# A change to a kernel

A Trainium2 kernel in raw Bass. Each change is traced through the code before it is run; then its result is given, and at the end why.

## The inputs

From the reference program:

~~~python
D_MODEL = 2048
BATCH = 1
SEQ = 256
DEPTH = 1
DEC_BATCH = 8
DEC_SEQ = 1
PAST_LEN = 2048
PAGE_SIZE = 128
A_HEADS = 12
A_HD = 64
A_W = A_HEADS * A_HD
BRANCHES = ((128, 1), (512, 4), (2048, 16))
MAX_WIN = max(w for w, _ in BRANCHES)
A_SCALE = A_HD ** -0.5
NUM_BUCKETS = 32
MAX_DISTANCE = MAX_WIN
POOL_WINDOWS = (2, 4, 8, 16)
POOL_G = len(POOL_WINDOWS)
POOL_W = D_MODEL - A_W
POOL_C = POOL_W // POOL_G
POOL_HIST = max(POOL_WINDOWS) - 1
IN_W = 3 * A_W + POOL_W
N_MEM = 256
X_HEADS = 4
X_HD = 128
X_W = X_HEADS * X_HD
X_SCALE = X_HD ** -0.5
N_GROUPS = 4
E_PER_GROUP = 8
N_EXPERTS = N_GROUPS * E_PER_GROUP
TOP_K = 2
D_EXPERT = 512
MOE_BLOCK = 128
EPS = 1e-6
kernel_name = "hymba_dilated_pool_hmoe_step"
~~~

The reference program's inputs, by name, type and shape:

~~~text
x_prompt: float32 [1, 256, 2048]
x_sample: float32 [8, 1, 2048]
cache_win_k: float32 [1, 8, 2048, 12, 64]
cache_win_v: float32 [1, 8, 2048, 12, 64]
state_pool: float32 [1, 8, 15, 1280]
cache_mem_k: float32 [1, 8, 256, 4, 128]
cache_mem_v: float32 [1, 8, 256, 4, 128]
mem_prompt: float32 [1, 256, 2048]
rel_bias: float32 [32, 12]
norm_mix_g: float32 [1, 2048]
w_in: float32 [1, 2048, 3584]
q_norm_g: float32 [1, 64]
k_norm_g: float32 [1, 64]
pool_w: float32 [1, 4, 320, 320]
pool_scale: float32 [1, 1280]
w_out: float32 [1, 2048, 2048]
norm_cross_g: float32 [1, 2048]
norm_mem_g: float32 [1, 2048]
w_cq: float32 [1, 2048, 512]
w_ck: float32 [1, 2048, 512]
w_cv: float32 [1, 2048, 512]
cq_norm_g: float32 [1, 128]
ck_norm_g: float32 [1, 128]
w_co: float32 [1, 512, 2048]
norm_ffn_g: float32 [1, 2048]
w_rg: float32 [1, 2048, 4]
b_rg: float32 [1, 4]
w_re: float32 [1, 2048, 32]
b_re: float32 [1, 32]
w_e_gate: float32 [1, 32, 2048, 512]
w_e_up: float32 [1, 32, 2048, 512]
w_e_down: float32 [1, 32, 512, 2048]
~~~

## The kernel

This version passes the check below. Parts that the changes do not touch are left out, as marked.

~~~python
from contextlib import ExitStack
import math
import numpy as np
import concourse.bass as bass
from concourse import mybir
F32 = mybir.dt.float32
I32 = mybir.dt.int32
U32 = mybir.dt.uint32
ALU = mybir.AluOpType
ACT = mybir.ActivationFunctionType
AX = mybir.AxisListType
P = 128
D = 2048
KT = D // P
SEQ = 256
PT = SEQ // P
NB = 8
TOK = SEQ + NB
H, HD = 12, 64
AW = H * HD
POOL_WINDOWS = (2, 4, 8, 16)
PG, PC = 4, 320
PW = PG * PC
# ... lines 24 to 26 left out
WB = 2048
NM = 256
# ... lines 29 to 31 left out
NE = NG * EG
DE = 512
EPS = 1e-6
NEG = -1e30
BLK = 32
# ... lines 37 to 42 stand in the diff
    exact = NBUCKET // 2
    ratio = np.log(np.maximum(n, 1) / exact) / np.log(MAXD / exact)
    large = np.minimum(exact + (ratio * (NBUCKET - exact)).astype(np.int64), NBUCKET - 1)
    return np.where(n < exact, n, large)
def bias_columns(dist):
    dist = np.asarray(dist)
    out = np.zeros((NBUCKET + 1, len(dist)), np.float32)
    for c, d in enumerate(dist):
        mult = sum(1 for w, s in BRANCHES if 0 <= d <= w and d % s == 0)
# ... lines 52 to 61 left out
VG = 3
VC = AW // VG
PAIRS = H // 2
UT = PW // P
PAD = 16
UW = PAD + TOK
UC = PAD + SEQ
# ... lines 69 to 75 stand in the diff
for _k, _w in CONST_W.items():
    CONST_AT[_k] = (_at, _at + _w)
    _at += _w
CONST_N = _at
def constants():
    c = np.zeros((P, CONST_N), np.float32)
    def part(name):
# ... lines 83 to 89 stand in the diff
    m[:, NE:2 * NE] = BLK * np.arange(NE)
    m[:, 2 * NE:2 * NE + 3] = 1.0
    m[NB:, 2 * NE + 2] = 0.0
    m[:, 2 * NE + 3:2 * NE + 3 + OVB] = np.arange(OVB)
    m[:, 2 * NE + 3 + OVB:] = np.arange(BLK)
    for g, lo, n in CORR:
        part("corr")[:, lo:lo + n] = POOL_WINDOWS[g] / (1.0 + np.arange(n))
    ps = part("pools").reshape(P, PG, NB)
# ... lines 98 to 100 left out
    for g in range(VG):
        for b in range(NB):
            for hh in range(4):
                part("hmask")[32 * g + 4 * b + hh, HD * hh:HD * hh + HD] = 1.0
                part("sel")[32 * g + 4 * b + hh, NB * g + b] = 1.0
# ... lines 106 to 118 stand in the diff
    return [i for i, x in enumerate(order) if x == name][j] + 1
def hybrid_decoder_layer(nc, a):
    with ExitStack() as ctx:
        def sem(name):
# ... lines 123 to 129 stand in the diff
        hreg = sb("hreg", [P, KT * TOK])
        Z = sb("Z", [P, 12576])
        qkm = sb("qkm", [P, 4096])
        ident = sb("ident", [P, P])
        tri = sb("tri", [P, P])
# ... lines 135 to 137 left out
        moec = sb("moec", [P, 2 * NE + 3 + OVB + BLK])
        poolsc = sb("poolsc", [P, PG, NB])
        corr = sb("corr", [P, NCORR])
        sel = sb("sel", [P, VG * NB])
        gT = sb("gT", [P, NGAIN])
# ... lines 143 to 145 left out
        st = sb("st", [P, 160])
# ... lines 147 to 151 left out
        ov_i = sb("ov_i", [1, OVB + 1], I32)
        hT = hreg[:].rearrange("p (k t) -> p k t", k=KT)
        slot2 = ring[:, 2, :]
        xraw = Z[:, 0:3 * D].rearrange("p (t n) -> p t n", t=3)
        memr = Z[:, 3 * D:5 * D].rearrange("p (t n) -> p t n", t=2)
        grow = Z[0:NGAIN, 10240:10368]
        dg = Z[:, 10368:10752].rearrange("p (t n) -> p t n", t=3)
        hmT = slot2[:, 0:KT * NM].rearrange("p (k t) -> p k t", k=KT)
# ... lines 160 to 169 stand in the diff
        sq = qkm[:, 1536:1536 + 2 * AW]
        mkT = qkm[:, H * SEQ:].rearrange("p (h m) -> p h m", h=XH)
        mv = Z[:, 9728:10752].rearrange("p (t n) -> p t n", t=2)
        mk = Z[:, 10752:11776].rearrange("p (t n) -> p t n", t=2)
        msq = Z[:, 11776:12288]
        z = Z[:, 0:9 * AW].rearrange("p (t n) -> p t n", t=3)
        qkT = qkm[:, 0:H * SEQ].rearrange("p (a h t) -> p a h t", a=2, h=PAIRS)
# ... lines 177 to 193 left out
        hmask = qkm[:, 0:VC]
        masked = s_in[:].rearrange("p a b c -> p (a b c)")[:, 0:VC]
        CK, CV, IN0 = 0, 1, 2
        POOLW = IN0 + NCH
        WOUT = POOLW + 1
        CQ, CO = WOUT + 4, WOUT + 5
# ... lines 200 to 245 left out
        down1 = [r.rearrange("p (k n) -> p k n", k=2) for r in (qkm[:, :], hreg[:, 0:4096])]
        pb = [ctx.enter_context(nc.psum_tensor(f"pb{i}", [P, 512], F32)) for i in range(8)]
        VB, AB = pb[0:4], pb[4:8]
        ident_landed, memg_landed = sem("ident_landed"), sem("memg_landed")
        first_landed, const_landed = sem("first_landed"), sem("const_landed")
        ck_landed = [sem(f"ck_landed{i}") for i in range(4)]
# ... lines 252 to 257 stand in the diff
        squared, mean_ready, root_ready = sem("squared"), sem("mean_ready"), sem("root_ready")
        scales_ready, diag_ready = sem("scales_ready"), sem("diag_ready")
        h_ready = sem("h_ready")
        zeros_ready, pads_ready = sem("zeros_ready"), sem("pads_ready")
        brow_stored, bias_landed = sem("brow_stored"), sem("bias_landed")
# ... lines 263 to 275 left out
        wq_scaled = sem("wq_scaled")
# ... lines 277 to 302 left out
        def cc(name, p=P):
            lo, hi = CONST_AT[name]
            return cdr[0:p, lo:hi]
# ... lines 306 to 322 stand in the diff
                eng.wait_ge(a_filled, a_at("u", 4 * (i - IN0 - 4) + 1))
            elif i == POOLW:
                eng.wait_ge(a_filled, a_at("map", UT - 1))
            elif i < CQ:
                eng.wait_ge(v_filled, v_at("out", 4 * (i - WOUT) + 3))
            elif i == CQ:
                eng.wait_ge(v_filled, v_at("cq", 3))
            else:
                eng.wait_ge(co_filled, KT)
        def key_ready(eng, b):
            eng.wait_ge(key_landed[b % 2], 80 * (b // 2 + 1))
        def val_ready(eng, b):
            eng.wait_ge(val_landed[b % 3], 64 * (b // 3 + 1))
        block = ctx.enter_context(nc.Block())
        @block.sync
        def _(sp):
            def big(i):
                if i >= 2:
                    piece_used(sp, i - 2)
                dst = wk(i)
                if IN0 <= i < POOLW:
                    n = i - IN0
                    src = a["w_in"][0][:, 512 * n:512 * n + 512].rearrange("(k p) n -> p k n", p=P)
                elif i == POOLW:
                    dst, src = pw, a["pool_w"][0].rearrange("g c d -> (g c) d").rearrange("(k p) d -> p k d", p=P)
                elif WOUT <= i < CQ:
                    n = i - WOUT
                    src = a["w_out"][0][:, 512 * n:512 * n + 512].rearrange("(k p) n -> p k n", p=P)
                else:
                    src = a[{CV: "w_cv", CQ: "w_cq", CO: "w_co"}[i]][0]
# ... lines 353 to 359 stand in the diff
            for j in range(4):
                sp.dma_start(wk(CK)[:, 4 * j:4 * j + 4], wck[:, 4 * j:4 * j + 4]).then_inc(ck_landed[j], 16)
            for t in range(2):
                sp.dma_start(xraw[:, t], a["x_prompt"][0, P * t:P * t + P]).then_inc(x_landed[t], 16)
            sp.dma_start(xraw[0:NB, 2], a["x_sample"][:, 0]).then_inc(x_landed[2], 16)
            big(CV)
            for w, lo, n in (("w_rg", 0, NG), ("w_re", NG, NE)):
                sp.dma_start(wr[:, :, lo:lo + n], a[w][0].rearrange("(k p) n -> p k n", p=P)).then_inc(router_landed, 16)
# ... lines 368 to 380 stand in the diff
            for i in range(IN0 + 2, IN0 + 5):
                big(i)
            sp.wait_ge(qk_normed, 1)
# ... lines 384 to 389 left out
            big(IN0 + 5)
            sp.wait_ge(a_freed, a_at("sin", 4))
            sp.wait_ge(v_freed, v_at("in", 4))
            for dst, src in ((a["win_v_prompt"][0, 0].rearrange("(t p) h e -> p t (h e)", p=P), z[:, 0:2, 2 * AW:3 * AW]),
                             (a["win_v_sample"][0, :, WB - 1].rearrange("b h e -> b (h e)"), z[0:NB, 2, 2 * AW:3 * AW])):
                sp.dma_start(dst, src).then_inc(rows_stored, 16)
# ... lines 396 to 398 left out
            sp.wait_ge(v_filled, v_at("score", 11))
            sp.dma_start(hmask, cc("hmask")).then_inc(hmask_landed, 16)
            big(WOUT)
            sp.wait_ge(a_freed, a_at("uout", 3))
# ... lines 403 to 408 left out
            def gate_up(i, e, half):
                for m in range(2):
                    w = a[("w_e_gate", "w_e_up")[m]][0]
                    src = w[e] if isinstance(i, int) else w[bass.ds(e, 1)].rearrange("o k n -> (o k) n")
# ... lines 413 to 415 left out
            def down(i, e):
                src = a["w_e_down"][0][e] if isinstance(i, int) else a["w_e_down"][0][bass.ds(e, 1)].rearrange("o k n -> (o k) n")
# ... lines 418 to 428 left out
            sp.wait_ge(v_filled, v_at("xsscore"))
            down(0, 0)
            sp.wait_ge(a_filled, a_at("xval", 3))
# ... lines 432 to 443 left out
            for q in range(2):
                for m in range(2):
                    src = a[("w_e_gate", "w_e_up")[m]][0][NE - 1].rearrange("(p k) n -> p k n", k=KT)
# ... lines 447 to 451 left out
            for q in range(4):
                c, f = slice(1024 * (q // 2), 1024 * (q // 2) + 1024), slice(2 * (q % 2), 2 * (q % 2) + 2)
                sp.dma_start(slot2.rearrange("p (k n) -> p k n", k=4)[:, f, c], w[:, f, c]).then_inc(last_landed[q], 16)
# ... lines 455 to 471 left out
        def _(pool):
# ... lines 473 to 478 left out
            def key_rows(b):
# ... lines 480 to 483 left out
                pool.dma_start(qrep[:, b % 2], qs_dram[b:b + 1, :].to_broadcast([P, AW])).then_inc(key_landed[b % 2], 16)
            def value_rows(b):
                if b >= 3:
                    pool.wait_ge(vals_used, b - 2)
                window_rows(1, b, vbuf[b % 3], val_landed[b % 3], z[b:b + 1, 2, 2 * AW:3 * AW])
            def memory_rows(kv, b, buf, landed):
# ... lines 490 to 496 stand in the diff
            for i in range(4):
                pool.dma_start(rbs[0:NBUCKET, i, 0:H], a["rel_bias"]).then_inc(const_landed, 16)
            for i, g in enumerate(("q_norm_g", "k_norm_g")):
                pool.dma_start(gqk[:, i, :], a[g].to_broadcast([P, HD])).then_inc(const_landed, 16)
            pool.dma_start(gck[:, 0, :], a["ck_norm_g"].to_broadcast([P, XD])).then_inc(const_landed, 16)
            pool.dma_start(b36[:, 0:NG], a["b_rg"].to_broadcast([P, NG])).then_inc(const_landed, 16)
# ... lines 503 to 510 left out
            pool.wait_ge(a_freed, a_at("sin", 4))
# ... lines 512 to 514 left out
            pool.wait_ge(v_filled, v_at("score", 11))
# ... lines 516 to 519 left out
            pool.wait_ge(v_freed, v_at("svals"))
# ... lines 521 to 524 left out
            pool.wait_ge(a_filled, a_at("map", UT - 1))
            pool.wait_ge(rows_stored, 6 * 16)
            for b in range(2, NB):
                pool.wait_ge(a_filled, a_at("kT", 2 * b - 3))
# ... lines 529 to 531 left out
            pool.wait_ge(v_filled, v_at("out", KT - 1))
            memory_rows(1, 7, xv[7], xv_landed)
        @block.tensor
        def _(pe):
            nv = na = 0
            mm = nc.tensor.matmul
            turn = nc.tensor.transpose
            def vbank(name):
                nonlocal nv
                if nv >= 4:
                    pe.wait_ge(v_freed, nv - 3)
                assert nv >= len(V_ORDER) or V_ORDER[nv] == name, (nv, name, V_ORDER[nv])
                nv += 1
                return VB[(nv - 1) % 4]
            def abank(name):
                nonlocal na
                if na >= 4:
                    pe.wait_ge(a_freed, na - 3)
                assert A_ORDER[na] == name, (na, name, A_ORDER[na])
                na += 1
                return AB[(na - 1) % 4]
            def all_emptied():
                pe.wait_ge(v_freed, nv)
                pe.wait_ge(a_freed, na)
            def project(xt, w, tile, bk, filled, n=512):
                for k in range(KT):
                    last = mm(bk[:, 0:n], xt[:, k, tile * P:tile * P + P], w[:, k, 0:n], start=(k == 0), stop=(k == KT - 1))
                last.then_inc(filled, 1)
            def project_sample(w, bk, n):
# ... lines 561 to 564 left out
                last.then_inc(a_filled, 1)
# ... lines 566 to 568 left out
            for j in range(8):
                bk = vbank("mem")
                for i in range(2):
                    for t in range(2):
                        last = turn(bk[:, NM * i + P * t:NM * i + P * t + P], memr[:, t, 2 * j + i:D:KT], ident[:])
                last.then_inc(v_filled, 1)
            pe.wait_ge(first_landed, 16 * N_FIRST)
            turn(vbank("gains")[:, 0:NGAIN], grow, ident[0:NGAIN, 0:NGAIN]).then_inc(v_filled, 1)
            def memory_keys(tile, bk, filled):
                for k in range(KT):
                    if k % 4 == 0:
                        pe.wait_ge(ck_landed[k // 4], 16)
                    if k % 2 == 0:
                        pe.wait_ge(v_freed, v_at("mem", k // 2))
                    last = mm(bk[:, :], hmT[:, k, tile * P:tile * P + P], wk(CK)[:, k, :], start=(k == 0), stop=(k == KT - 1))
# ... lines 584 to 596 stand in the diff
            mm(bk[0:H, 0:384], rb[0:33], ohp[0:33, :], start=True, stop=True).then_inc(v_filled, 1)
            bk = vbank("bias")
            mm(bk[:, 0:NDEC], rbs[0:33].rearrange("p i h -> p (i h)"), ohs[0:33, :], start=True, stop=True)\
                .then_inc(v_filled, 1)
            pe.wait_ge(diag_ready, 1)
            bk = vbank("scale")
            for t in range(3):
# ... lines 604 to 611 stand in the diff
                bk = abank("mk")
                for j in range(2):
                    for t in range(2):
                        last = turn(bk[:, P * (2 * j + t):P * (2 * j + t) + P],
                                    mk[:, t, P * (2 * pair + j):P * (2 * pair + j) + P], ident[:])
                last.then_inc(a_filled, 1)
            pe.wait_ge(h_ready, KT)
            for n in range(5):
                width = 512 if n < 4 else 256
                piece_landed(pe, IN0 + n)
# ... lines 622 to 632 stand in the diff
                    piece_landed(pe, IN0 + 4 + c // 4)
                w = wk(IN0 + 4 + c // 4)[:, :, P * (c % 4):P * (c % 4) + P]
                bk = abank("u")
                for k in range(KT):
                    last = mm(bk[:, 0:TOK], w[:, k, :], hT[:, k, :], start=(k == 0), stop=(k == KT - 1))
                last.then_inc(a_filled, 1)
            def channel_rows(first, end):
                pe.wait_ge(a_freed, a_at("u", end - 1))
                bk = abank("uout")
                for j in range(first, end):
                    last = turn(bk[0:32, P * (j - first):P * (j - first) + P], uT[:, j, UW - 32:UW], ident[:])
                last.then_inc(a_filled, 1)
            def turn_queries_keys():
                pe.wait_ge(qk_normed, 3)
                for s in range(2):
                    for pair in range(0, PAIRS, 2):
# ... lines 649 to 653 left out
                        last.then_inc(a_filled, 1)
            def score(p):
                if p == 0:
                    pe.wait_ge(a_freed, a_at("qk", 5))
                banks = [vbank("score"), vbank("score")]
                for lo, rows, n in ((0, slice(0, P), P), (P, slice(P, SEQ), SEQ)):
                    for i in range(2):
                        r = slice(64 * i, 64 * i + 64)
                        last = mm(banks[i][:, lo:lo + n], qkT[r, 0, p, rows], qkT[r, 1, p, 0:n], start=True, stop=True)
                        if lo:
                            last.then_inc(v_filled, 1)
            def turn_probs(p):
                pe.wait_ge(probs_ready, p + 1)
                for i in range(2):
# ... lines 668 to 670 left out
                    last.then_inc(a_filled, 1)
            def value(p):
                pe.wait_ge(a_freed, a_at("turn", 2 * p + 1))
# ... lines 674 to 678 left out
                last.then_inc(a_filled, 1)
# ... lines 680 to 704 left out
            channels(7)
            value(4)
            turn_probs(5)
            pe.wait_ge(keys_used, NB)
            for hf in range(2):
                bk = vbank("sscore")
                for t, n in enumerate(DEC_ROWS):
# ... lines 712 to 717 stand in the diff
                pe.wait_ge(s_probs, hf + 1)
                bk = abank("sturn")
                for t, n in enumerate(DEC_ROWS):
                    last = turn(bk[0:n, P * t:P * t + P], psm[:, hf, DEC_OFF[t]:DEC_OFF[t] + n], ident[:])
                last.then_inc(a_filled, 1)
            GROUP = [[(0, 0, P), (1, 0, P), (2, 0, 64)], [(2, 64, 64), (3, 0, P), (4, 0, P)],
                     [(5, 0, P), (6, 0, P), (7, 0, 64)], [(7, 64, 64), (8, 0, P), (9, 0, P)]]
            pe.wait_ge(state_landed, 16)
            bk = vbank("state")
            for g in range(PG):
                for j, r, n in GROUP[g]:
# ... lines 729 to 735 stand in the diff
                parts = []
                lo = kt * P
                while lo < kt * P + P:
                    g, d = lo // PC, lo % PC
# ... lines 740 to 747 left out
                last.then_inc(a_filled, 1)
            sv = vbank("svals")
            def sample_values(b):
# ... lines 751 to 755 left out
                last.then_inc(vals_used if b < NB - 1 else v_filled, 1)
            pe.wait_ge(a_freed, a_at("sturn", 1))
            sample_values(0)
            channel_rows(8, 10)
            piece_landed(pe, POOLW)
            kt = 0
            for b in range(1, NB):
                for _ in range(2 if b in (3, 4, 6) else 1):
                    pool_map(kt)
# ... lines 765 to 775 stand in the diff
                w = wk(WOUT + o // 4)[:, :, P * (o % 4):P * (o % 4) + P]
                bk = vbank("out")
# ... lines 778 to 783 stand in the diff
                last.then_inc(v_filled, 1)
                b, t = o // 2, o % 2
                if t == 0:
                    pe.wait_ge(xk_landed[b % 2], 16 * (b // 2 + 1))
                bk = abank("kT")
# ... lines 789 to 798 stand in the diff
                if KT - 1 in ks:
                    last.then_inc(v_filled, 1)
            def query_sum(h):
                bk = abank("qsum")
                pe.wait_ge(acc_done, KT - 1)
                mm(bk[:, 0:TOK], ones[:], SUMS[0][0], start=True, stop=False)
                pe.wait_ge(squared, SQ_CQ + h + 1)
                mm(bk[:, 0:TOK], ones[:], sqq[h % 2], start=False, stop=True).then_inc(a_filled, 1)
            def cross_score(h, bk=None):
# ... lines 808 to 811 left out
                last.then_inc(v_filled, 1)
            def cross_turn(h):
# ... lines 814 to 819 left out
                last.then_inc(a_filled, 1)
            def cross_value(h):
                pe.wait_ge(a_freed, a_at("xturn", h))
# ... lines 823 to 826 left out
                last.then_inc(a_filled, 1)
# ... lines 828 to 845 left out
            pe.wait_ge(a_freed, a_at("kT", KT - 1))
# ... lines 847 to 850 left out
            last.then_inc(v_filled, 1)
# ... lines 852 to 857 left out
            last.then_inc(a_filled, 1)
            cross_turn(3)
            cross_value(2)
            pe.wait_ge(a_freed, a_at("xsturn"))
# ... lines 862 to 868 left out
            last.then_inc(a_filled, 1)
            cross_value(3)
            pe.wait_ge(a_freed, a_at("xsvals"))
            turn(abank("xsturned")[:, 0:P], osb, ident[:]).then_inc(a_filled, 1)
# ... lines 873 to 908 left out
            last.then_inc(v_filled, 1)
# ... lines 910 to 914 left out
            last.then_inc(v_filled, 1)
# ... lines 916 to 924 left out
            mm(bk[:, 0:96], tri[:], pairs, start=False, stop=True).then_inc(v_filled, 1)
# ... lines 926 to 978 left out
            def expert(i, last_of_all=False):
# ... lines 980 to 1000 left out
                nc.tensor.transpose(pb[2][:, 0:P], hid, ident[:]).then_inc(hidT_filled, 1)
# ... lines 1002 to 1028 left out
            mm(pb[1][:, 0:NE], ones[0:NE, :], over_cols, start=True, stop=True).then_inc(over_filled, 1)
# ... lines 1030 to 1064 left out
        def _(act):
            na = nroot = nsq = 0
            copy = nc.scalar.copy
            def filled(name):
                nonlocal na
                assert A_ORDER[na] == name, (na, name, A_ORDER[na])
                na += 1
                act.wait_ge(a_filled, na)
                return AB[(na - 1) % 4]
            def freed(ins):
                ins.then_inc(a_freed, 1)
            parts = 0
            def cache_part(n=1):
                nonlocal parts
                for _ in range(n):
                    b, kv, q = parts // 8, parts // 4 % 2, parts % 4
                    parts += 1
                    src = a[("cache_win_k", "cache_win_v")[kv]][0, b, 1:WB].rearrange("s h e -> s (h e)")
                    dst = a[("win_k_sample", "win_v_sample")[kv]][0, b, 0:WB - 1].rearrange("s h e -> s (h e)")
                    if q == 3:
                        act.dma_start(dst[2032:WB - 1], src[2032:WB - 1]).then_inc(copied, 16)
# ... lines 1086 to 1088 left out
            def square(out, src, **kw):
                nonlocal nsq
                nsq += 1
                nc.scalar.activation(out, src, ACT.Square, **kw).then_inc(squared, 1)
            def roots(src, dst):
# ... lines 1094 to 1096 left out
                nc.scalar.activation(dst, src, ACT.Sqrt).then_inc(root_ready, 1)
# ... lines 1098 to 1100 left out
            act.dma_start(ident[:], cc("ident")).then_inc(ident_landed, 16)
            act.dma_start(gT[:, KT:2 * KT], a["norm_mem_g"][0].rearrange("(p k) -> p k", k=KT)).then_inc(memg_landed, 16)
            for i, g in enumerate(("norm_mix_g", "norm_mem_g", "norm_cross_g", "norm_ffn_g")):
                act.dma_start(grow[KT * i:KT * i + KT], a[g][0].rearrange("(k p) -> k p", p=P)).then_inc(first_landed, 16)
            act.dma_start(grow[4 * KT:4 * KT + UT], a["pool_scale"][0].rearrange("(k p) -> k p", p=P)).then_inc(first_landed, 16)
            act.dma_start(grow[4 * KT + UT:NGAIN], a["cq_norm_g"]).then_inc(first_landed, 16)
# ... lines 1107 to 1111 left out
            for t in range(3):
                n = P if t < 2 else NB
                act.wait_ge(x_landed[t], 16)
# ... lines 1115 to 1118 left out
            freed(nc.scalar.mul(mk[:, 0, :], filled("ck")[:, :], st[:, 21:22]))
            cache_part(2)
            for k in range(KT):
                freed(copy(xT[:, k, :], filled("x")[:, 0:TOK]))
                if k % 8 == 7:
                    cache_part()
            act.wait_ge(a_freed, a_at("ck"))
            act.wait_ge(v_freed, v_at("ck"))
            for t in range(2):
# ... lines 1128 to 1134 stand in the diff
            cache_part(2)
            for n in range(5):
                width = 512 if n < 4 else 256
                if n == 3:
                    act.wait_ge(a_freed, na)
                    act.wait_ge(v_freed, v_at("in", 2))
                    for done, t in enumerate((2, 0, 1)):
                        if done:
                            act.wait_ge(qk_normed, done)
                        head_squares(z, t, P if t < 2 else NB, 2 * AW, sq, 2 * H)
# ... lines 1145 to 1151 left out
            def channels(j):
                freed(copy(uT[:, j, PAD:UW], filled("u")[:, 0:TOK]))
                if j:
                    cache_part(2 if j == 7 else 1)
# ... lines 1156 to 1199 left out
            channels(6)
# ... lines 1201 to 1203 left out
            channels(7)
            value(4)
            turned(5)
            for hf in range(2):
                act.wait_ge(s_biased, hf + 1)
# ... lines 1209 to 1214 stand in the diff
            for hf in range(2):
                bk = filled("sturn")
                for t, n in enumerate(DEC_ROWS):
# ... lines 1218 to 1224 stand in the diff
                if j in (6, 9):
                    cache_part()
            freed(copy(z[:, :, 0:2 * TOK].rearrange("p g (i t) -> p g i t", i=2)[:, :, :, SEQ:TOK],
                       filled("sel")[:, 0:2 * VG * NB].rearrange("p (i g b) -> p g i b", i=2, g=VG)))
            def tile_square(o, added, at, base):
# ... lines 1230 to 1232 left out
                square(SUMS[base // (KT - 1)][0 if o == 0 else 1 + o % 2], xT[:, o, :], scale=1.0 if base else (EPS / D) ** 0.5)
# ... lines 1234 to 1237 left out
            def query_square(h):
                act.wait_ge(v_filled, v_at("cq", h))
# ... lines 1240 to 1244 left out
            def cross_exps(h):
                act.wait_ge(biased, PAIRS + h + 1)
                bk, q = VB[(v_at("xscore", h) - 1) % 4], 4 * (h % 2)
                for j in range(2):
                    last = nc.scalar.activation(xprb[:, h % 2, NM * j:NM * j + NM], bk[:, NM * j:NM * j + NM], ACT.Exp,
                                                bias=st[:, 96 + q + j:97 + q + j], scale=-1.0, accum_out=st[:, 104 + q + j:105 + q + j])
# ... lines 1251 to 1324 left out
            def expert(i, last_of_all=False):
                act.wait_ge(gu_used[1], i + 1)
                nc.scalar.activation(ge, pb[1][:, 0:P], ACT.Exp, scale=-1.0).then_inc(gate_exp, 1)
# ... lines 1328 to 1352 left out
        def _(dve):
            nv = nseq = nroot = nsq = 0
            V = nc.vector
            TT = V.tensor_tensor
            def filled(name=None):
                nonlocal nv
                assert name is None or V_ORDER[nv] == name, (nv, name, V_ORDER[nv])
                nv += 1
                dve.wait_ge(v_filled, nv)
                return VB[(nv - 1) % 4]
            def freed(ins):
                ins.then_inc(v_freed, 1)
# ... lines 1365 to 1377 left out
            def head_norm(rows, t, n, heads, width, squares, gains, done):
# ... lines 1379 to 1387 left out
                for i in range(gains.shape[1]):
                    part = r3[:, i * per:(i + 1) * per, :]
# ... lines 1390 to 1411 left out
            dve.wait_ge(v_freed, nv)
            link(V.tensor_scalar(gT[:, NGAIN - 1:NGAIN], gT[:, NGAIN - 1:NGAIN], -XD ** -0.5, None, ALU.mult))
# ... lines 1414 to 1418 left out
            mean_root(st[:, 0:3], st[:, 3:6], st[:, 6:9], st[:, 9:12], D)
            for t in range(3):
                last = V.tensor_scalar(dg[:, t, :], ident[:], st[:, 9 + t:10 + t], None, ALU.mult)
# ... lines 1422 to 1428 stand in the diff
            dve.wait_ge(v_freed, nv)
            dve.wait_ge(a_freed, a_at("x", KT - 1))
            scaled_rows(0)
# ... lines 1432 to 1440 stand in the diff
            def project(n, width=512):
                freed(V.tensor_copy(z[:, 1, 512 * n:512 * n + width], filled("in")[:, 0:width]))
            def sample_scores(b):
                key_ready(dve, b)
                rows = kbuf[b % 2]
# ... lines 1446 to 1456 stand in the diff
                head_norm(z, t, P if t < 2 else NB, 2 * H, HD, sq, gqk, qk_normed)
            project(3)
            sample_scores(0)
            sample_scores(1)
            project(4, 256)
            sample_scores(2)
            def enter(p):
                if p >= 2:
                    dve.wait_ge(a_filled, a_at("turn", 2 * (p - 2) + 1))
# ... lines 1466 to 1471 left out
                dve.wait_ge(v_freed, nv)
# ... lines 1473 to 1484 left out
            def pool_sums(tiles, levels, only_last=None):
                j0, n = tiles[0], len(tiles)
                link(TT(S0[:, 0:n, 1:UC], uT[:, j0:j0 + n, 1:UC], uT[:, j0:j0 + n, 0:UC - 1], ALU.add))
                for lv in range(1, levels):
                    src, dst = (S0, S1) if lv % 2 else (S1, S0)
# ... lines 1490 to 1492 left out
                    link(TT(dst[:, i, lo:UC], src[:, i, lo:UC], src[:, i, lo - d:UC - d], ALU.add))
            def pool_mean(g, r, n, j, i, tiles):
                w, S = POOL_WINDOWS[g], (S0, S1, S0, S1)[g]
                lo = CORR[g][1]
                s = S[r:r + n, i:i + tiles, PAD:UC]
                link(TT(s[:, :, 0:w - 1], s[:, :, 0:w - 1], corr[r:r + n, lo:lo + w - 1].unsqueeze(1).to_broadcast([n, tiles, w - 1]), ALU.mult))
# ... lines 1499 to 1504 stand in the diff
                sample_scores(p + 3)
                normalise(p)
                if p == 4:
                    dve.wait_ge(a_freed, a_at("u", 2))
                    dve.wait_ge(a_filled, a_at("uout", 0))
# ... lines 1510 to 1516 left out
            for hf in range(2):
                bk = filled("sscore")
                freed(V.tensor_tensor_reduce(psm[:, hf, :], bk[:, 0:NDEC], biasS, 1.0, -3 * NEG, ALU.add, ALU.min, st[:, 112 + hf:113 + hf]))
                dve.wait_ge(v_freed, nv)
                dve.nop().then_inc(s_biased, 1)
            dve.wait_ge(a_filled, a_at("uout", 1))
# ... lines 1523 to 1528 left out
            dve.wait_ge(a_freed, a_at("u", 7))
            dve.wait_ge(a_filled, a_at("uout", 2))
# ... lines 1531 to 1534 left out
            dve.wait_ge(a_filled, a_at("val", 5))
            V.memset(z[:, :, AW:2 * AW], 0.0).then_inc(pvals_zero, 1)
            bk = filled("state")
            for g, r, n, j, tiles in ((0, 0, P, 0, 2), (0, 0, 64, 2, 1), (1, 64, 64, 2, 1), (1, 0, P, 3, 2),
                                      (2, 0, P, 5, 2), (2, 0, 64, 7, 1), (3, 64, 64, 7, 1), (3, 0, P, 8, 2)):
                u = uT[r:r + n, j:j + tiles, UC:UW]
                if j == 8:
                    dve.wait_ge(a_filled, a_at("uout", 3))
# ... lines 1543 to 1546 left out
            dve.wait_ge(v_freed, nv)
# ... lines 1548 to 1554 left out
            TT(wr[:], wr[:], gT[:, 3 * KT:4 * KT].unsqueeze(2).to_broadcast([P, KT, 36]), ALU.mult).then_inc(wr_scaled, 1)
            def add_squares(o, base, done):
# ... lines 1557 to 1559 left out
                if o:
                    acc = SUMS[done // (KT - 1)]
                    TT(acc[0], acc[0], acc[1 + o % 2], ALU.add).then_inc(acc_done, 1)
            for o in range(KT):
                freed(TT(xT[:, o, :], filled("out")[:, 0:TOK], xT[:, o, :], ALU.add))
                if o == 2:
                    dve.wait_ge(a_filled, a_at("sel"))
                    V.memset(q_flat, 0.0)
# ... lines 1568 to 1578 stand in the diff
                bk = VB[(v_at("cq", h) - 1) % 4]
                dve.wait_ge(a_freed, a_at("qsum", h))
                link(V.reciprocal(rq, rq))
                link(V.scalar_tensor_tensor(out=xqT[:, h, :], in0=bk[:, 0:TOK], scalar=gT[:, NGAIN - 1:NGAIN], in1=rq,
                                            op0=ALU.mult, op1=ALU.mult))
                dve.nop().then_inc(q_ready, 1)
            def cross_least(h):
                dve.wait_ge(v_filled, v_at("xscore", h))
# ... lines 1587 to 1601 left out
            def emptied():
                nonlocal nv
                nv += 1
                dve.nop().then_inc(v_freed, 1)
# ... lines 1606 to 1621 left out
            V.tensor_copy(q_flat[:, :, 0:NB * NB:NB + 1], xqT[:, :, SEQ:TOK]).then_inc(qown_ready, 1)
# ... lines 1623 to 1628 left out
            dve.wait_ge(v_filled, v_at("xsscore"))
            V.tensor_reduce(st[:, 112:113], VB[(v_at("xsscore") - 1) % 4][:, 0:NM], AX.X, ALU.min).then_inc(s_biased, 1)
# ... lines 1631 to 1633 left out
            dve.nop().then_inc(v_freed, 1)
            V.tensor_scalar(xps, xps, st[:, 122:123], None, ALU.mult).then_inc(s_probs, 1)
            for o in range(KT):
                dve.wait_ge(co_filled, o + 1)
                TT(xT[:, o, :], pb[o % 4][:, 0:TOK], xT[:, o, :], ALU.add).then_inc(co_added, 1)
# ... lines 1639 to 1646 left out
            dve.wait_ge(v_freed, nv)
# ... lines 1648 to 1670 left out
            dve.nop().then_inc(v_freed, 1)
# ... lines 1672 to 1698 left out
            TT(before[:, 3 * NE:4 * NE], before[:, 2 * NE:3 * NE], pairs[:, 2, :], ALU.add).then_inc(pairs_ready, 1)
            TT(lg2, lg, b(gmax, NG), ALU.subtract).then_inc(exp_in, 1)
            TT(e2, m2, m1, ALU.subtract).then_inc(exp_in, 1)
# ... lines 1702 to 1707 left out
            dve.nop().then_inc(v_freed, 1)
# ... lines 1709 to 1722 left out
            def blocks_over():
# ... lines 1724 to 1728 left out
                V.tensor_scalar(over_cols, tri[0:NE, 0:NE], cm2[0:NE, 0, :], None, ALU.mult).then_inc(over_cols_ready, 1)
# ... lines 1730 to 1750 left out
            def choose(i):
# ... lines 1752 to 1760 left out
                V.tensor_tensor(pick, pick, st[:, 9:12].unsqueeze(2).to_broadcast([P, 3, BLK]), ALU.mult).then_inc(pick_ready, 1)
                V.tensor_scalar(slots[:], slots[:], -float(BLK), None, ALU.add).then_inc(slots_moved, 1)
            def weigh(i):
                V.tensor_tensor(eqg, eq, gates[:].unsqueeze(3).to_broadcast([P, 2, 3, BLK]), ALU.mult).then_inc(eqg_ready, 1)
                dve.wait_ge(eqg_ready, i + 1)
                V.tensor_tensor(gw, eqg[:, 0].unsqueeze(2).to_broadcast([P, 3, 4, BLK]),
                                eqg[:, 1].unsqueeze(2).to_broadcast([P, 3, 4, BLK]), ALU.add).then_inc(gw_ready, 1)
# ... lines 1768 to 1848 left out
~~~

## The check

Each version is built for the chip and then run in the instruction-level simulator with its race detector on. The run must end, and the outputs must be finite and agree with the reference within bounds. A version can fail by a data race, a semaphore race, a deadlock, NaN or inf, wrong values, a read of memory that it has not written, or a refusal by the build. The simulator fills memory that was never written with NaN and refuses most reads of bytes that still belong to an earlier tile. The race detector takes semaphore waits and drains, with what follows from them, as order. Queue order serves between TensorE's matmuls and transposes, except in the row-tile case below; on another engine it does not order a compute instruction's write after an earlier compute instruction's read, whatever the distance. It also counts as data races, when nothing orders them, two engines on one PSUM bank and 32-partition quadrant, reads included; two matmuls from different row tiles of one tiling mode into one bank and quadrant; and two Pool instructions in which different Q7 cores both read or both write the same 16 partitions, the cores being counted from each operand's start partition. A wait on an engine's compute instruction covers its earlier compute instructions. Most reads of SBUF or PSUM bytes last written under another tensor's name are refused, padding included.

## Change 1, to the kernel above

~~~diff
--- before.py
+++ after.py
@@ -37,6 +37,7 @@
 OVB = 2 * TOK // BLK
 NBLK = NE + OVB
 NBUCKET, MAXD = 32, 2048
+REPS = 32
 BRANCHES = ((128, 1), (512, 4), (2048, 16))
 def bucket(dist):
     n = np.asarray(dist, dtype=np.int64)
@@ -69,7 +70,7 @@
 NGAIN = 4 * KT + UT + 1
 CORR = [(g, sum(w - 1 for w in POOL_WINDOWS[:g]), w - 1) for g, w in enumerate(POOL_WINDOWS)]
 NCORR = sum(n for _, _, n in CORR)
-CONST_W = dict(ident=P, tri=P, moe=NE + NE + 3 + OVB + BLK, corr=NCORR, pools=PG * NB, flip=P, hmask=VC, sel=VG * NB,
+CONST_W = dict(ident=P, tri=P, moe=NE + NE + 3 + OVB + BLK, corr=NCORR, pools=PG * NB, hmask=VC, sel=VG * NB,
                ohp=384, ohs=NDEC)
 CONST_AT = {}
 _at = 0
@@ -83,7 +84,6 @@
         a, b = CONST_AT[name]
         return c[:, a:b]
     part("ident")[:] = np.eye(P)
-    part("flip")[:] = np.eye(P)[::-1]
     part("tri")[:] = np.triu(np.ones((P, P)), 1)
     m = part("moe")
     m[:, 0:NE] = NE - np.arange(NE)
@@ -106,13 +106,13 @@
     part("ohp")[0:NBUCKET + 1] = bias_columns([255 - v for v in range(384)])
     part("ohs")[0:NBUCKET + 1] = bias_columns(DEC_DIST)
     return c
-V_ORDER = (["mem"] * 8 + ["gains"] + ["ck"] + ["bias"] * 2 + ["scale"] + ["cv", "in", "in"] + ["flip"] * 6 + ["in"] * 3
+V_ORDER = (["mem"] * 8 + ["gains"] + ["ck"] + ["bias"] * 2 + ["scale"] + ["cv"] * 2 + ["in"] * 5
            + ["score"] * 12 + ["sscore"] * 2 + ["state", "svals"] + ["out"] * KT + ["cq"] * 3 + ["xscore"] * 2 + ["cq"] + ["xscore"] * 2
            + ["xsscore", "ssum", "logits", "pos"])
-A_ORDER = (["ck"] + ["x"] * 16 + ["cv"] + ["mk"] * 2 + ["in", "sin"] * 5
+A_ORDER = (["ck"] + ["x"] * 16 + ["mk"] * 2 + ["in", "sin"] * 5
            + ["u"] + ["qk"] * 6 + ["u", "u"] + ["turn"] * 2 + ["u", "uout", "val"] + ["turn"] * 2
            + ["u", "val"] + ["turn"] * 2 + ["u", "uout", "val"] + ["turn"] * 2 + ["u", "val"] + ["turn"] * 2
-           + ["u", "val"] + ["turn"] * 2 + ["u", "uout", "val"] + ["sturn"] * 2 + ["u", "uout"] + ["map"] * UT + ["sel"]
+           + ["u", "val"] + ["turn"] * 2 + ["u", "u", "uout", "val"] + ["sturn"] * 2 + ["uout"] + ["map"] * UT + ["sel"]
            + ["kT"] * KT + ["qsum"] * 3 + ["xturn", "qsum", "xval"] + ["xturn"] * 2 + ["xval", "xsturn", "xturn", "xval", "xsvals",
                                                                                       "xval", "xsturned"])
 def nth(order, name, j=0):
@@ -123,7 +123,7 @@
             return ctx.enter_context(nc.semaphore(name))
         def sb(name, shape, dt=F32):
             return ctx.enter_context(nc.sbuf_tensor(name, shape, dt))
-        bias_dram = nc.dram_tensor("bias_rows", (H, 384), F32, kind="Internal").ap()
+        bias_dram = nc.dram_tensor("bias_rows", (H, REPS, 384), F32, kind="Internal").ap()
         qs_dram = nc.dram_tensor("sample_queries", (NB, AW), F32, kind="Internal").ap()
         ring = sb("ring", [P, 3, 8192])
         xT = sb("xT", [P, KT, TOK])
@@ -160,10 +160,7 @@
         rb = psm[:, 0, 0:H]
         rbs = psm[:, 0, 16:144].rearrange("p (i h) -> p i h", i=4)
         bias = slot2[:, 4608:4608 + H * SEQ].rearrange("p (h j) -> p h j", h=H)
-        bias_flat = slot2[:, 4608:4608 + H * SEQ]
         biasS = slot2[:, 7680:7680 + NDEC]
-        flip = slot2[:, 8192 - P:8192]
-        hankel = qkm[:, 0:H * SEQ]
         ohp = qkm[:, 0:384]
         ohs = qkm[:, 384:384 + NDEC]
         brow = qkm[:, 768:768 + 384]
@@ -252,6 +249,7 @@
         x_landed = [sem(f"x_landed{i}") for i in range(3)]
         mem_landed = [sem("mem_landed0"), sem("mem_landed1")]
         w_landed = [sem("w_landed0"), sem("w_landed1")]
+        cq_landed = [sem(f"cq_landed{i}") for i in range(4)]
         v_filled, v_freed = sem("v_filled"), sem("v_freed")
         a_filled, a_freed = sem("a_filled"), sem("a_freed")
         dve_seq = sem("dve_seq")
@@ -306,17 +304,17 @@
         def wk(i):
             return ring[:, i % 2, :].rearrange("p (k n) -> p k n", k=KT)
         def piece_landed(eng, i):
-            assert i != CK
+            assert i not in (CK, CQ)
             eng.wait_ge(w_landed[i % 2], 16 * (i // 2 + i % 2))
         def v_at(name, j=0):
             return nth(V_ORDER, name, j)
         def a_at(name, j=0):
             return nth(A_ORDER, name, j)
-        N_FIRST, N_CONST = 6, 18
+        N_FIRST, N_CONST = 6, 17
         SQ_OUT, SQ_CQ, SQ_CO = 10, 10 + KT, 14 + KT
         def piece_used(eng, i):
             if i in (CK, CV):
-                eng.wait_ge(v_filled, v_at(("ck", "cv")[i]))
+                eng.wait_ge(v_filled, v_at("ck") if i == CK else v_at("cv", 1))
             elif i < IN0 + 4:
                 eng.wait_ge(v_filled, v_at("in", i - IN0))
             elif i < POOLW:
@@ -353,7 +351,11 @@
                     src = src.rearrange("(p k) n -> p k n", k=KT) if i == CV else src.rearrange("(k p) n -> p k n", p=P)
                     if i == CO:
                         dst = ring[:, i % 2, :].rearrange("p (k n) -> p k n", k=XH)
-                sp.dma_start(dst, src).then_inc(w_landed[i % 2], 16)
+                if i == CQ:
+                    for j in range(4):
+                        sp.dma_start(dst[:, 4 * j:4 * j + 4], src[:, 4 * j:4 * j + 4]).then_inc(cq_landed[j], 16)
+                else:
+                    sp.dma_start(dst, src).then_inc(w_landed[i % 2], 16)
             for t in range(2):
                 sp.dma_start(memr[:, t], a["mem_prompt"][0, P * t:P * t + P]).then_inc(mem_landed[t], 16)
             wck = a["w_ck"][0].rearrange("(p k) n -> p k n", k=KT)
@@ -368,13 +370,13 @@
             sp.dma_start(b36[:, NG:36], a["b_re"].to_broadcast([P, NE])).then_inc(router_landed, 16)
             big(IN0)
             sp.wait_ge(v_freed, v_at("bias", 0))
-            sp.dma_start(bias_dram[:, :], brow[0:H, :]).then_inc(brow_stored, 16)
+            sp.dma_start(bias_dram[:, :, :], brow[0:H, :].unsqueeze(1).to_broadcast([H, REPS, 384])).then_inc(brow_stored, 16)
+            big(IN0 + 1)
             sp.wait_ge(brow_stored, 16)
-            sp.wait_ge(v_freed, v_at("bias", 1))
-            sp.dma_start(hankel.rearrange("p (h j) -> p h j", h=H),
-                         bass.AP(tensor=bias_dram.tensor, offset=0, ap=[[1, P], [384, H], [1, SEQ]]))\
-                .then_inc(bias_landed, 16)
-            big(IN0 + 1)
+            for r in range(0, P, REPS):
+                sp.dma_start(bias[r:r + REPS],
+                             bass.AP(tensor=bias_dram.tensor, offset=P - 1 - r, ap=[[384 - 1, REPS], [384 * REPS, H], [1, SEQ]]))\
+                    .then_inc(bias_landed, 16)
             sp.wait_ge(mk_normed, 3)
             sp.dma_start(a["mem_k_prompt"][0, 0].rearrange("(t p) h e -> p t (h e)", p=P), mk).then_inc(mem_stored, 16)
             sp.dma_start(a["mem_v_prompt"][0, 0].rearrange("(t p) h e -> p t (h e)", p=P), mv).then_inc(mem_stored, 16)
@@ -490,7 +492,7 @@
                 c = a[("cache_mem_k", "cache_mem_v")[kv]][0, b].rearrange("(t p) h e -> p t (h e)", p=P)
                 pool.dma_start(buf, c).then_inc(landed, 16)
             for dst, src in ((rb[0:NBUCKET], a["rel_bias"]), (ohp[0:33], cc("ohp", 33)), (ohs[0:33], cc("ohs", 33)),
-                             (tri[:], cc("tri")), (flip, cc("flip")), (moec[:], cc("moe")), (corr[:], cc("corr")),
+                             (tri[:], cc("tri")), (moec[:], cc("moe")), (corr[:], cc("corr")),
                              (poolsc[:].rearrange("p g b -> p (g b)"), cc("pools")), (sel[:], cc("sel"))):
                 pool.dma_start(dst, src).then_inc(const_landed, 16)
             pool.wait_ge(zeros_ready, 1)
@@ -584,13 +586,6 @@
                 last.then_inc(filled, 1)
             memory_keys(0, abank("ck"), a_filled)
             memory_keys(1, vbank("ck"), v_filled)
-            for t in range(3):
-                pe.wait_ge(x_landed[t], 16)
-            for k in range(KT):
-                bk = abank("x")
-                for t in range(2):
-                    turn(bk[:, P * t:P * t + P], xraw[:, t, P * k:P * k + P], ident[:])
-                turn(bk[:, SEQ:TOK], xraw[0:NB, 2, P * k:P * k + P], ident[0:NB, 0:NB]).then_inc(a_filled, 1)
             pe.wait_ge(const_landed, 16 * N_CONST)
             pe.wait_ge(zeros_ready, 2)
             bk = vbank("bias")
@@ -604,8 +599,18 @@
                 n = P if t < 2 else NB
                 last = mm(bk[:, P * t:P * t + n], ones[0:n, :], dg[0:n, t, 0:n], start=True, stop=True)
             last.then_inc(v_filled, 1)
+            for t in range(3):
+                pe.wait_ge(x_landed[t], 16)
             piece_landed(pe, CV)
-            project(hmT, wk(CV), 0, abank("cv"), a_filled)
+            cv0 = vbank("cv")
+            for k in range(KT):
+                last = mm(cv0[:, :], hmT[:, k, 0:P], wk(CV)[:, k, :], start=(k == 0), stop=(k == KT - 1))
+                if k == KT - 1:
+                    last.then_inc(v_filled, 1)
+                bk = abank("x")
+                for t in range(2):
+                    turn(bk[:, P * t:P * t + P], xraw[:, t, P * k:P * k + P], ident[:])
+                turn(bk[:, SEQ:TOK], xraw[0:NB, 2, P * k:P * k + P], ident[0:NB, 0:NB]).then_inc(a_filled, 1)
             project(hmT, wk(CV), 1, vbank("cv"), v_filled)
             pe.wait_ge(mk_normed, 2)
             for pair in range(2):
@@ -622,11 +627,6 @@
                 project(hT, wk(IN0 + n), 0, abank("in"), a_filled, width)
                 project_sample(wk(IN0 + n), abank("sin"), width // 4)
                 project(hT, wk(IN0 + n), 1, vbank("in"), v_filled, width)
-                if n == 1:
-                    pe.wait_ge(bias_landed, 16)
-                    for f in range(6):
-                        mm(vbank("flip")[:, :], flip, hankel[:, 512 * f:512 * f + 512], start=True, stop=True)\
-                            .then_inc(v_filled, 1)
             def channels(j):
                 c = 2 + j
                 if c % 4 == 0:
@@ -712,6 +712,7 @@
                     last = turn(bk[:, DEC_OFF[t]:DEC_OFF[t] + n], s_in[0:n, t, hf, :], ident[0:n, 0:n])
                 last.then_inc(v_filled, 1)
             channels(8)
+            channels(9)
             channel_rows(5, 8)
             value(5)
             for hf in range(2):
@@ -729,7 +730,6 @@
                     last = mm(bk[r:r + n, NB * j:NB * j + NB], state[0:NB * HIST, P * j + r:P * j + r + n],
                               poolsc[0:NB * HIST, g, :], start=True, stop=True)
             last.then_inc(v_filled, 1)
-            channels(9)
             def pool_map(kt):
                 pe.wait_ge(pooled, 1 if kt < 7 else 2)
                 bk = abank("map")
@@ -765,11 +765,12 @@
                     kt += 1
                 sample_values(b)
             assert kt == UT
-            pe.wait_ge(v_freed, v_at("svals"))
-            bk = abank("sel")
-            for i in range(2):
-                last = mm(bk[:, 24 * i:24 * i + 24], masked[0:96, P * i:P * i + P], sel[0:96, :], start=True, stop=True)
-            last.then_inc(a_filled, 1)
+            def choose_heads():
+                pe.wait_ge(v_freed, v_at("svals"))
+                bk = abank("sel")
+                for i in range(2):
+                    last = mm(bk[:, 24 * i:24 * i + 24], masked[0:96, P * i:P * i + P], sel[0:96, :], start=True, stop=True)
+                last.then_inc(a_filled, 1)
             for o in range(KT):
                 if o % 4 == 0:
                     piece_landed(pe, WOUT + o // 4)
@@ -778,6 +779,8 @@
                 for i, k in enumerate([*range(PAIRS, KT), *range(PAIRS)]):
                     if o == 0 and k == PAIRS:
                         pe.wait_ge(a_freed, a_at("map", UT - 1))
+                    if o == 0 and k == KT - 1:
+                        choose_heads()
                     if o == 0 and k == 0:
                         pe.wait_ge(a_freed, a_at("sel"))
                     last = mm(bk[:, 0:TOK], w[:, k, :], mix(k), start=(i == 0), stop=(i == KT - 1))
@@ -789,10 +792,11 @@
                 for h in range(XH):
                     last = turn(bk[:, P * h:P * h + P], xk[b % 2][:, t, XD * h:XD * h + XD], ident[:])
                 last.then_inc(a_filled, 1)
-            pe.wait_ge(wq_scaled, 4)
             def cross_query(h, bk=None, ks=range(KT)):
                 bk = bk or vbank("cq")
                 for k in ks:
+                    if h == 0 and k % 4 == 0:
+                        pe.wait_ge(wq_scaled, k // 4 + 1)
                     if h == 0 and k == KT - 1:
                         pe.wait_ge(v_freed, v_at("out", KT - 1))
                     last = mm(bk[:, 0:TOK], wk(CQ)[:, k, XD * h:XD * h + XD], xT[:, k, :], start=(k == 0), stop=(k == KT - 1))
@@ -1128,7 +1132,6 @@
                 if t:
                     act.wait_ge(mk_normed, t)
                 head_squares(mk, t, P, XW, msq, XH)
-            freed(nc.scalar.mul(mv[:, 0, :], filled("cv")[:, :], st[:, 21:22]))
             cache_part(2)
             for pair in range(2):
                 freed(copy(mkT[:, 2 * pair:2 * pair + 2, :].rearrange("p j t -> p (j t)"), filled("mk")[:, :]))
@@ -1209,6 +1212,7 @@
                 nc.scalar.activation(psm[:, hf, :], psm[:, hf, :], ACT.Exp, bias=st[:, 112 + hf:113 + hf], scale=-1.0,
                                      accum_out=st[:, 114 + hf:115 + hf]).then_inc(s_exped, 1)
             channels(8)
+            channels(9)
             channel_rows(5, 8)
             value(5)
             act.wait_ge(pvals_zero, 1)
@@ -1218,7 +1222,6 @@
                     src = bk[0:n, P * t:P * t + P].rearrange("p (i x) -> p i x", i=4)[:, :, 0:H].rearrange("p i (g s) -> p i g s", g=VG)
                     last = copy(pvals_own(t, n, hf), src)
                 freed(last)
-            channels(9)
             channel_rows(8, 10)
             for j in range(UT):
                 freed(nc.scalar.mul(mixP[:, j, :], filled("map")[:, 0:TOK], gT[:, 4 * KT + j:4 * KT + j + 1]))
@@ -1422,7 +1425,7 @@
             last.then_inc(diag_ready, 1)
             freed(V.tensor_scalar(mk[:, 1, :], filled("ck")[:, :], st[:, 22:23], None, ALU.mult))
             dve.wait_ge(const_landed, 16 * N_CONST)
-            freed(V.tensor_copy(brow[0:H, :], filled("bias")[0:H, 0:384]))
+            freed(V.tensor_scalar(brow[0:H, :], filled("bias")[0:H, 0:384], -1.0, None, ALU.mult))
             freed(V.tensor_scalar(biasS, filled("bias")[:, 0:NDEC], -1.0, None, ALU.mult))
             V.tensor_scalar(gqk[:, 0, :], gqk[:, 0, :], -HD ** -0.5, None, ALU.mult)
             freed(V.tensor_copy(rbc[:], filled("scale")[:, 0:TOK]))
@@ -1432,9 +1435,9 @@
             V.memset(uT[:, :, 0:PAD], 0.0)
             for t in range(2):
                 head_norm(mk, t, P, XH, XD, msq, gck, mk_normed)
-            freed(V.tensor_scalar(mv[:, 1, :], filled("cv")[:, :], st[:, 22:23], None, ALU.mult))
+            for t in range(2):
+                freed(V.tensor_scalar(mv[:, t, :], filled("cv")[:, :], st[:, 21 + t:22 + t], None, ALU.mult))
             dve.wait_ge(v_freed, nv)
-            dve.wait_ge(a_freed, a_at("cv"))
             dve.nop().then_inc(mk_normed, 1)
             V.memset(kbuf[0][96:P, 1:3], 0.0)
             V.memset(kbuf[1][96:P, 1:3], 0.0).then_inc(pads_ready, 1)
@@ -1446,11 +1449,8 @@
                 link(TT(rows, rows, qrep[:, b % 2].unsqueeze(1).to_broadcast([P, 3, AW]), ALU.mult))
                 V.tensor_reduce(s_in[:, :, b // 4, 32 * (b % 4):32 * (b % 4) + H], rows.rearrange("p t (h e) -> p t h e", e=HD),
                                 AX.X, ALU.add).then_inc(keys_used, 1)
-            for n in range(2):
+            for n in range(3):
                 project(n)
-            for f in range(6):
-                freed(V.tensor_scalar(bias_flat[:, 512 * f:512 * f + 512], filled("flip")[:, :], -1.0, None, ALU.mult))
-            project(2)
             dve.wait_ge(v_freed, nv)
             dve.wait_ge(a_freed, a_at("sin", 2))
             for t in (2, 0, 1):
@@ -1499,6 +1499,7 @@
                 u = uT[r:r + n, j:j + tiles, PAD:UC]
                 link(V.scalar_tensor_tensor(out=u, in0=s, scalar=1.0 / w, in1=u, op0=ALU.mult, op1=ALU.subtract))
             dve.wait_ge(keys_stored, 16)
+            dve.wait_ge(bias_landed, 16 * (P // REPS))
             dve.wait_ge(a_freed, a_at("qk", 5))
             for p in range(5):
                 enter(p)
@@ -1568,11 +1569,11 @@
                     V.memset(s_flat, 0.0).then_inc(own_zero, 1)
                 if o:
                     add_squares(o - 1, SQ_OUT, 0)
-                if o in (KT - 3, KT - 2):
-                    piece_landed(dve, CQ)
-                    for k in range(8 * (o - KT + 3), 8 * (o - KT + 3) + 8, 4):
-                        w = wk(CQ)[:, k:k + 4, :]
-                        TT(w, w, gT[:, 2 * KT + k:2 * KT + k + 4].unsqueeze(2).to_broadcast([P, 4, 512]), ALU.mult).then_inc(wq_scaled, 1)
+                if o >= KT - 4:
+                    k = 4 * (o - KT + 4)
+                    dve.wait_ge(cq_landed[o - KT + 4], 16)
+                    w = wk(CQ)[:, k:k + 4, :]
+                    TT(w, w, gT[:, 2 * KT + k:2 * KT + k + 4].unsqueeze(2).to_broadcast([P, 4, 512]), ALU.mult).then_inc(wq_scaled, 1)
             add_squares(KT - 1, SQ_OUT, 0)
             def query_norm(h):
                 dve.wait_ge(v_filled, v_at("cq", h))
~~~

### Trace

1. The diff, hunk by hunk.
- `REPS = 32` is added. The `flip` constant leaves `CONST_W`, `constants()` and the Pool loads, and `N_CONST` goes 18 to 17.
- `V_ORDER`: `cv` twice, `flip` gone, five `in` together. `A_ORDER`: no `cv`; the last `u` moves before `uout, val`.
- `bias_dram` becomes (12, 32, 384). `bias_flat`, `flip`, `hankel` go.
- `cq_landed[0..3]` replaces `w_landed[0]` for CQ.
- `piece_used(CV)` waits for the second `cv`.
- SP stores `brow` 32 times and loads `bias` directly in four DMAs. `bias_landed` is now waited on by DVE.
- PE: x transposes move after `scale` and interleave with `cv0`; flip matmuls go; `channels(9)` is earlier; `choose_heads` sits inside `out` 0; `wq_scaled` waits are split.
- ACT: the `mv[:,0]` copy goes, `channels(9)` is earlier. DVE: both `mv` tiles, negated `brow`, `wq` scaling at o = 12..15.

2. V bank order. Positions are mem 1-8, gains 9, ck 10, bias 11-12, scale 13, cv 14-15, in 16-20, score 21-32. PE takes `cv0 = vbank("cv")` at nv = 13 (wait v_freed 10, bank VB[1]), then cv1 at nv = 14 (wait 11), then the five `in`. DVE drains ck, bias, bias, scale, cv, cv, `project(0..2)`, `project(3)`, `project(4)`. The sequences match.

3. A bank order. ck 1, x 2-17, mk 18-19, then in/sin. The `u` entries number 1, 3, 4, 5, 6, 7, 8, then two, making 10. PE runs `channels(7)`, `value(4)`, `turn_probs(5)`, `channels(8)`, `channels(9)`, `channel_rows(5, 8)`, `value(5)`, sturn twice, `channel_rows(8, 10)`. ACT runs the same. The list has `u, val, turn, turn, u, u, uout, val, sturn, sturn, uout`. It agrees.

4. Does the earlier `channels(9)` form a cycle? `abank("u")` for j = 9 needs `val` 4 freed, and ACT does that before `turned(5)`. The following `uout` needs the first turn of pair 5, also earlier in ACT. c = 11 has 11 % 4 = 3, so its weights landed with j = 6. SP's `big(WOUT)` waits for u 9, which now comes sooner. The question closes.

5. Interleaving of `cv0` with x transposes. The accumulation sits in VB[1] and the transposes in AB banks. The Trainium skill on PSUM makes `first_mm` clear bits only in the written bank and quadrants, so a transpose in another bank does not disturb the running sum. From the fifth on, each `abank("x")` needs a slot freed by ACT's copy loop, whose predecessor is the `ck` multiply. ACT waits for no `cv` there. DVE waits for `a_at("x", KT - 1)` only after freeing bias, bias and scale, so PE can always reach x 15.

6. Can PE's earlier wait on const, zeros and diag block? These waits now precede the x transposes. DVE frees `bias` and builds `dg` before its own wait on x 15, and Pool's printed wait there is `zeros_ready`. Pool's printed const loads are 8 + 4 + 2 + 1 + 1 = 16; the old list gave 17 against 18, so the same single unprinted load makes 17 now. Lines 503-510 are left out, and nothing printed puts it behind x.

7. `mv[:, 0]` by DVE. It is Z 9728:10240, overlapping `memr` tile 1 and not `xraw` (Z 0:6144). The reads of `memr` by PE precede v_filled 14. ACT's squares precede the root that gives `st[:, 21:23]`. Tile 1 covers `grow` and `dg`, whose PE reads precede `cv`. `dve.wait_ge(v_freed, nv)` covers both copies before the third `mk_normed`, so SP's store of `mv` is ordered and the dropped `a_freed` wait is no longer owed.

8. The store and reload of bias. SP waits for bias 0 freed, then stores `brow[0:H]` with a zero-step middle dim of 32. The skill page on DMA lets a source repeat, and the destination names each element once. The load for partition p = r + q reads at 127 - r + 383q + 12288h + j. Subtracting 384q for replica q leaves 127 - p + j. For p = 0 this spans 127..382; for p = 127, 0..255. All lie inside 384. The old path gave `hankel[127 - p, h, j]`, that is row element 127 - p + j, then times -1; the sign is now in `brow`. Same values. All 32 replicas are written, and `brow_stored` is awaited at 16 before the first load.

9. Counts and reuse around bias. Four loads give 64, and `16 * (P // REPS)` is 64, so the shared semaphore is awaited only at its full total. DVE waits before `enter(0)`, ahead of the first bias add. The destination is slot2 4608:7680; `hmT` ends at 4096 and `biasS` starts at 7680. Square scratch, if it lay there, is finished before DVE's roots, hence before bias 0 is freed.
`brow` (qkm 768:1152) is later overwritten by ACT's `qkT`. Is its DMA read ordered without the old PE wait? SP waits for `brow_stored` before it issues `big(IN0 + 2)`; PE waits for that piece before `in` 2, and `qk` follows. `sq` starts at 1536, clear of `brow`. It closes.

10. SP order. `big(IN0 + 1)` waits for v_filled 15 (cv1), which needs CV, x and const but nothing SP issues later. Including the second `cv` matters, since both projections read the slot.

11. CQ. CQ = 14, an even slot; CO = 15, odd, with 8 counted pieces: 16 * (7 + 1) = 128. Dropping CQ from `w_landed[0]` leaves no printed later user short. Four separate semaphores each reach 16. The slot's earlier content, piece 12, is released by `out` 11. DVE at o = 12 has freed out 12 before waiting for `cq_landed[0]`, so no wait returns to it. The SP lines around `big(CQ)` are left out. The parts are k = 0, 4, 8, 12 at o = 12, 13, 14, 15.

12. PE side of CQ. `cross_query(0)` at k = 0 waits for 1, at 4 for 2, at 8 for 3, at 12 for 4. k = 0..3 read xT 0..3, added before o = 12. k = 12..14 follow the scaling at o = 15, and k = 15 also waits for out 15 freed. Later heads follow head 0. Some call lines are left out.

13. `choose_heads`. The order is k = 6..15 then 0..5. At k = 15 PE waits for svals freed, fills `sel` after the ten maps and before the first kT; `A_ORDER` has that place. ACT drains ten maps, then `sel`. k = 0 waits for `sel` freed. k = 6..15 read the mixed pool rows under the map 9 wait. DVE frees svals before reaching `out` 0, so no cycle forms, and the banks differ.

14. No fault follows from the printed lines. The riskiest new access is the direct skewed load of `bias`, closed by `sp.wait_ge(brow_stored, 16)` before it and `dve.wait_ge(bias_landed, 16 * (P // REPS))` after it. What remains uncertain is a hidden user of slot2 4608:7680 or a hidden wait near the left-out SP and Pool lines. The forecast is a pass.

Verdict before the run: it passes the check (chance of passing: 83 in 100).

### Result

The version passed the check. It also gave the right result on a Trainium2 chip.

## Why change 1 passed

A near version failed with a data race:

~~~text
RaceCondition: Single-core race (core 0)
WRITE(ring) without proper synchronization with prior op READ(ring) which is PE instruction #135, but this WRITE is only synchronized with PE instructions through #131. The current op is SDMA packets on HWDGE queue of SP (qSPDynamicHW) engines 0,1,2,3,4,5,6,7,8,9,10,11,12,13,14,15 (#15 on engine 0).
Prior Instruction I-575 :  PE Matmult wait:S[v_freed]>=11 out=[dt.float32@pb2_set:[[512, 128], [1, 512]]] in=[dt.float32@ring_set+8192:[[24576, 128], [1, 512]], dt.float32@ring_set+16512:[[24576, 128], [1, 128]]] start_tensor_calc=True stop_tensor_calc=False tile_size=(128, 128) tile_position=(0, 0) 
[cut]
~~~

From that version to this one:

~~~diff
--- before.py
+++ after.py
@@ -161,5 +161,4 @@
         rbs = psm[:, 0, 16:144].rearrange("p (i h) -> p i h", i=4)
         bias = slot2[:, 4608:4608 + H * SEQ].rearrange("p (h j) -> p h j", h=H)
-        bias_flat = slot2[:, 4608:4608 + H * SEQ]
         biasS = slot2[:, 7680:7680 + NDEC]
         ohp = qkm[:, 0:384]
@@ -316,5 +315,5 @@
         def piece_used(eng, i):
             if i in (CK, CV):
-                eng.wait_ge(v_filled, v_at(("ck", "cv")[i]))
+                eng.wait_ge(v_filled, v_at("ck") if i == CK else v_at("cv", 1))
             elif i < IN0 + 4:
                 eng.wait_ge(v_filled, v_at("in", i - IN0))
~~~

`V_ORDER` now holds `["cv"] * 2`. PE fills `cv0` as v_filled 14, and the second projection, `project(hmT, wk(CV), 1, vbank("cv"), v_filled)`, as 15. Both read ring slot 1. `big(IN0 + 1)` is piece 3 and writes that same slot, so its `piece_used(sp, 1)` must cover the later reader. This version does so with `v_at("cv", 1)`, which is 15.

The near version waits on `v_at(("ck", "cv")[i])`, which for CV is the first `cv`, 14. Its message fits exactly. The read is a matmul with `start_tensor_calc=True` on `ring_set+8192` (slot 1) and `ring_set+16512` (`hmT`, tile 1). Its output is `pb2`, after `v_freed>=11`: the first matmul of the second projection. The message does not name the WRITE's source line, but the only wait that differs between the two versions is the one in `piece_used` for CV, and its user here is the load of piece `IN0 + 1`. The PE count agrees: 32 + 1 + 32 + 2 + 3 = 70 matmuls and turns come before `cv0`, and each k adds four, so the last `cv0` matmul is #131, the three turns of the last x bank are #132 to #134, and #135 opens the second projection.

The deciding rule is the checker's, shown by the message: a DMA write needs a semaphore wait, or a drain with what follows from it, that covers a compute engine's last read of those bytes. The slots and counts come from the code. In this version a wait for 15 covers every CV read. The old single V-side `cv` was tile 1, the later of the two projections, so `v_at("cv")` was enough there.

The trace in hindsight. The forecast was right. Step 10 decided it: `big(IN0 + 1)` "waits for v_filled 15 (cv1)" and "both projections read the slot". The near run confirms that 14 is too early. Step 2's bank and wait for `cv1` (`vbank` at nv = 14, wait 11) match the message's `pb2` and `v_freed>=11`. Step 14 ranked the skewed `bias` load as riskiest; its span 127..382 and total 64 recount correctly. Steps 6, 11 and 12 leaned on left-out Pool, SP and call lines, and step 9 on an "if" about square scratch; the pass settles those doubts for the simulator, and the chip run gave the right result.

To carry over. When a change adds an entry to an order list or moves a consumer between lists, check every wait that looks up that name by first occurrence. The wait that frees a weight slot must cover the last matmul that reads it.
